# A change to a kernel

A Trainium2 kernel in Tile. Each change is traced through the code before it is run; then its result is given, and at the end why.

## The inputs

From the reference program:

~~~python
D_MODEL = 1024
BATCH = 1
SEQ = 256
DEPTH = 2
PLE_DIM = 256
N_ATTN_HEADS = 4
ATTN_HALF_DIM = 64
ATTN_V_DIM = 2 * ATTN_HALF_DIM
ATTN_WIDTH = N_ATTN_HEADS * 2 * ATTN_HALF_DIM
N_RWKV_HEADS = 8
RWKV_HEAD_DIM = 64
RWKV_WIDTH = N_RWKV_HEADS * RWKV_HEAD_DIM
DECAY_LORA = 64
AAA_LORA = 64
GATE_LORA = 128
RWKV_COLS = 3 * RWKV_WIDTH + DECAY_LORA + AAA_LORA + GATE_LORA
N_BRANCHES = 2
IN_COLS = 3 * ATTN_WIDTH + RWKV_COLS + N_BRANCHES * D_MODEL
D_FF = -(-8 * D_MODEL // (3 * 256)) * 256
NUM_BUCKETS = 32
MAX_DISTANCE = 128
Q_BLOCK = 128
NORM_EPS = 1e-6
SUBLN_EPS = 1e-5
GN_EPS = 64e-5
kernel_name = "hybrid_diffattn_rwkv7_gated_block"
_drawn_inputs = setup_inputs
def setup_inputs(seed: int = 0) -> dict:
    key = jax.random.key(seed)
    ks = iter(jax.random.split(key, 40))
    nrm = lambda shape, scale: jax.random.normal(next(ks), shape, jnp.float32) * scale
    gain = lambda shape: 1.0 + nrm(shape, 0.02)
    L, D = DEPTH, D_MODEL
    return {
        "x": nrm((BATCH, SEQ, D), 1.0),
        "p": nrm((DEPTH, BATCH, SEQ, PLE_DIM), 1.0),
        "rel_bias": nrm((NUM_BUCKETS, N_ATTN_HEADS, 2), 0.5),
        "norm_mix": gain((L, D)),
        "w_in": nrm((L, D, IN_COLS), D ** -0.5),
        "lam_q1": nrm((L, ATTN_HALF_DIM), 0.1),
        "lam_k1": nrm((L, ATTN_HALF_DIM), 0.1),
        "lam_q2": nrm((L, ATTN_HALF_DIM), 0.1),
        "lam_k2": nrm((L, ATTN_HALF_DIM), 0.1),
        "attn_subln": gain((L, ATTN_V_DIM)),
        "rwkv_mu": jax.random.uniform(next(ks), (L, RWKV_COLS), jnp.float32, 0.0, 1.0),
        "rwkv_w0": jax.random.uniform(next(ks), (L, RWKV_WIDTH), jnp.float32, -6.0, -1.0),
        "rwkv_w2": nrm((L, DECAY_LORA, RWKV_WIDTH), 0.1 * DECAY_LORA ** -0.5),
        "rwkv_a0": nrm((L, RWKV_WIDTH), 0.5),
        "rwkv_a2": nrm((L, AAA_LORA, RWKV_WIDTH), 0.5 * AAA_LORA ** -0.5),
        "rwkv_g2": nrm((L, GATE_LORA, RWKV_WIDTH), GATE_LORA ** -0.5),
        "rwkv_kk": 0.85 + nrm((L, RWKV_WIDTH), 0.05),
        "rwkv_ka": 1.0 + nrm((L, RWKV_WIDTH), 0.05),
        "rwkv_rk": nrm((L, N_RWKV_HEADS, RWKV_HEAD_DIM), 0.1),
        "rwkv_lnx_w": gain((L, RWKV_WIDTH)),
        "rwkv_lnx_b": nrm((L, RWKV_WIDTH), 0.02),
        "w_out_attn": nrm((L, ATTN_WIDTH, D), ATTN_WIDTH ** -0.5),
        "w_out_rwkv": nrm((L, RWKV_WIDTH, D), RWKV_WIDTH ** -0.5),
        "w_out": nrm((L, D, D), D ** -0.5),
        "norm_ffn": gain((L, D)),
        "w_ffn_gate": nrm((L, D, D_FF), D ** -0.5),
        "w_ffn_up": nrm((L, D, D_FF), D ** -0.5),
        "w_ffn_down": nrm((L, D_FF, D), D_FF ** -0.5),
        "norm_ple": gain((L, D)),
        "w_ple": nrm((L, PLE_DIM, D), PLE_DIM ** -0.5),
        "w_ple_gate": nrm((L, D, D), D ** -0.5),
        "norm_final": gain((D,)),
    }
def setup_inputs(seed=0):
    import zlib
    import numpy as np
    out = dict(_drawn_inputs(seed))
    spreads = {}
    factors = {'attn_subln': 5.231,
     'rwkv_w2': 8.0,
     'rwkv_kk': 3.964,
     'rwkv_ka': 2.772,
     'rwkv_lnx_w': 7.861,
     'rwkv_lnx_b': 6.96,
     'norm_ffn': 3.266,
     'norm_ple': 8.0,
     'norm_final': 2.887}
    for name, (base, spread) in spreads.items():
        noise = np.random.default_rng([zlib.crc32(name.encode()), seed]).standard_normal(out[name].shape)
        drawn = base * np.exp(spread * noise) if base else spread * noise
        out[name] = __import__('jax').numpy.asarray(drawn.astype(out[name].dtype))
    for name, factor in factors.items():
        out[name] = (out[name] * factor).astype(out[name].dtype)
    return out
~~~

## The kernel

This version passes the check below. Parts that the changes do not touch are left out, as marked.

~~~python
import math
from contextlib import ExitStack
import numpy as np
import concourse.bass as bass
import concourse.tile as tile
from concourse import mybir
from concourse._compat import with_exitstack
F32 = mybir.dt.float32
F32R = mybir.dt.float32r
I32 = mybir.dt.int32
AF = mybir.ActivationFunctionType
ALU = mybir.AluOpType
AX = mybir.AxisListType
P = 128
D = 1024
T = 256
L = 2
KT = D // P
DFF = 2816
NF = DFF // P
# ... lines 21 to 26 stand in the diff
K_ID, K_J, K_TRI, K_MG, K_M1, K_IND, K_BO, K_ONE, K_LT, K_GE, K_P0, K_P1, K_EYE = (
    0, 128, 256, 384, 512, 576, 578, 706, 834, 835, 836, 837, 838)
NCST = 838 + 256
def w_in_order():
    rw = [12 + i for i in (12, 13, 4, 5, 6, 7, 0, 1, 2, 3, 8, 9, 10, 11)]
    return rw, list(range(0, 8)), list(range(26, 42))
@with_exitstack
def trunk(ctx: ExitStack, tc: tile.TileContext, x_in, p_in, ws, par, lora, cst, fin, relb, onehot, out):
    nc = tc.nc
    V, A, G, PE = nc.vector, nc.scalar, nc.gpsimd, nc.tensor
    cp = ctx.enter_context(tc.tile_pool(name="cp", bufs=1))
    wp = ctx.enter_context(tc.tile_pool(name="wp", bufs=3))
    sp = ctx.enter_context(tc.tile_pool(name="sp", bufs=NSLOT))
    tp = ctx.enter_context(tc.tile_pool(name="tp", bufs=2))
    ps = ctx.enter_context(tc.tile_pool(name="ps", bufs=3, space=bass.MemoryType.PSUM))
    dp = ctx.enter_context(tc.tile_pool(name="dp", bufs=1, space=bass.MemoryType.DRAM))
    uid = [0]
    def nm(s):
        uid[0] += 1
        return f"{s}_{uid[0]}"
    def slot(shape, dt=F32, s="s"):
        return sp.tile(shape, dt, tag="s", name=nm(s))
    def slot8(shape, dt=F32, s="s8"):
        return sp.tile(shape, dt, tag="s8", bufs=3, name=nm(s))
    def small(shape, dt=F32, tag="sm", bufs=8):
        return tp.tile(shape, dt, tag=tag, bufs=bufs, name=nm(tag))
    def psmm():
        return ps.tile([P, 512], F32, tag="mm", bufs=3, name=nm("mm"))
    def psax():
        return ps.tile([P, 512], F32, tag="ax", bufs=5, name=nm("ax"))
    nblk = ws.shape[2] // P
    class Stream:
        def __init__(self, l):
            self.l, self.pos, self.made = l, 0, []
        def make(self):
# ... lines 62 to 71 stand in the diff
        def take(self, n):
            c, o = divmod(self.pos, BPC)
            assert o + n <= BPC
            while len(self.made) <= min(c + LEAD, (nblk - 1) // BPC):
                self.make()
            wh, wl = self.made[c]
            self.pos += n
            return wh[:, o * P:(o + n) * P], wl[:, o * P:(o + n) * P]
    def three(dst, lh, ll, rh, rl, first, last):
# ... lines 81 to 95 stand in the diff
    tri = cs[:, K_TRI:K_TRI + P]
    ind2 = cs[:, K_IND:K_IND + 2]
    bones = cs[:, K_BO:K_BO + P]
    ones = cs[:, K_ONE:K_ONE + P]
    pr = cp.tile([P, L, NPAR], F32, name="pr")
    nc.sync.dma_start(out=pr, in_=par.rearrange("l p n -> p l n"))
    gf = cp.tile([P, KT], F32, name="gf")
    nc.sync.dma_start(out=gf, in_=fin)
    xs = cp.tile([P, KT, T], F32, name="xs")
    for i in range(4):
        nc.sync.dma_start(out=xs[:, 2 * i:2 * i + 2], in_=x_in[:, 2 * i:2 * i + 2])
    def rsqrt(x, n):
        i = small([P, n], I32)
        V.tensor_scalar(out=i, in0=x.bitcast(I32), scalar1=1, scalar2=None, op0=ALU.logical_shift_right)
        y = small([P, n], I32)
        V.tensor_scalar(out=y, in0=i, scalar1=-1.0, scalar2=1597463007.0, op0=ALU.mult, op1=ALU.add)
        y = y.bitcast(F32)
        for _ in range(3):
            t = small([P, n])
            V.tensor_mul(t, y, y)
            u = small([P, n])
            V.scalar_tensor_tensor(out=u, in0=t, scalar=-0.5, in1=x, op0=ALU.mult, op1=ALU.mult)
            y2 = small([P, n])
            V.scalar_tensor_tensor(out=y2, in0=u, scalar=1.5, in1=y, op0=ALU.add, op1=ALU.mult)
            y = y2
        return y
    def rms_head(g8):
        acc = None
        hs = []
        for k in range(KT):
# ... lines 126 to 133 left out
            sq = tp.tile([P, T], F32, tag="t1", bufs=3, name=nm("sq"))
# ... lines 135 to 137 left out
            else:
                a2 = tp.tile([P, T], F32, tag="acc", bufs=2, name=nm("acc"))
                V.tensor_add(a2, acc, sq)
                acc = a2
        pt = psax()
        for tb in range(2):
            PE.matmul(pt[:, tb:tb + 1], acc[:, tb * P:(tb + 1) * P], ones[:, 0:1], start=True, stop=True)
        ms = small([P, 2])
        V.tensor_scalar(out=ms, in0=pt[:, 0:2], scalar1=1.0 / D, scalar2=1e-6, op0=ALU.mult, op1=ALU.add)
        y = rsqrt(ms, 2)
        rs = small([P, 2], tag="rs", bufs=2)
        V.tensor_copy(rs, y)
        R = tp.tile([P, 2, P], F32, tag="R", bufs=1, name=nm("R"))
        V.tensor_copy(R, rs.unsqueeze(2).broadcast_to([P, 2, P]))
        pb = psax()
        for tb in range(2):
            PE.matmul(pb[:, tb * P:(tb + 1) * P], R[:, tb], ident, start=True, stop=True)
        bc = tp.tile([P, T], F32, tag="bc", bufs=2, name=nm("bc"))
        V.tensor_copy(bc, pb[:, 0:T])
        return hs, rs, bc
    def over2(bc):
        return bc.unsqueeze(1).broadcast_to([P, 2, T])
    def split(src, scale, hi, lo):
        A.activation(hi, src, AF.Copy, scale=scale)
        V.scalar_tensor_tensor(out=lo, in0=src, scalar=scale, in1=hi.bitcast(F32),
                               op0=ALU.mult, op1=ALU.subtract)
    bias = cp.tile([P, 8, T], F32, name="bias")
    def make_bias():
        rb = slot([33, 8], F32, "rb")
        oh = slot([33, 384], F32, "oh")
# ... lines 168 to 176 left out
        for i in range(4):
            rev = slot([P, 2, T], F32, "rev")
            src = bass.AP(va.tensor, va.offset + 2 * i * 384, [[1, P], [384, 2], [1, T]])
            nc.sync.dma_start(out=rev, in_=src)
            pj = psax()
            PE.matmul(pj, cs[:, K_J:K_J + P], rev, start=True, stop=True)
            A.copy(bias[:, 2 * i:2 * i + 2], pj)
    def layer(l):
        st = Stream(l)
        pl = pr[:, l]
        rw, at, gt = w_in_order()
        lam_init = 0.8 - 0.6 * math.exp(-0.3 * l)
        lo_sb = cp.tile([P, 3, 512], F32, name=nm("lora"), tag="lora")
        nc.sync.dma_start(out=lo_sb, in_=lora[l])
        w2x, a2, g2 = lo_sb[0:65, 0], lo_sb[64:128, 1], lo_sb[:, 2]
        omu = small([P, 14], tag="omu", bufs=1)
        V.tensor_scalar(out=omu, in0=pl[:, C_MU:C_MU + 14], scalar1=-1.0, scalar2=1.0, op0=ALU.mult, op1=ALU.add)
# ... lines 194 to 197 left out
        oka = small([P, 4], tag="oka", bufs=1)
        V.tensor_scalar(out=oka, in0=pl[:, C_KA:C_KA + 4], scalar1=-0.5, scalar2=1.0, op0=ALU.mult, op1=ALU.add)
        hs, rs, bc = rms_head(pl[:, C_NM:C_NM + KT])
        lp = small([P, 2], tag="lp", bufs=1)
        V.tensor_mul(lp, pl[:, C_LAM:C_LAM + 4:2], pl[:, C_LAM + 1:C_LAM + 4:2])
        plm = psax()
        PE.matmul(plm[:, 0:2], ones, lp, start=True, stop=True)
        le = small([P, 2], tag="le", bufs=1)
        A.activation(le, plm[:, 0:2], AF.Exp)
# ... lines 207 to 247 stand in the diff
            for jj in range(2):
                for tb in range(2):
# ... lines 250 to 257 stand in the diff
            pa = psax()
            for jj in range(2):
                j = 2 * jp + jj
                PE.matmul(pa[:, jj * T:(jj + 1) * T], a2[:, j * P:(j + 1) * P], zl[64:128, 0], start=True, stop=True)
                A.activation(th[:, j], pa[:, jj * T:(jj + 1) * T], AF.Tanh, scale=0.5, bias=ha0[:, j:j + 1])
        kk = slot([P, 4, T], F32, "kk")
        kq = slot([P, 4, T], F32, "kq")
        for j in range(4):
            A.activation(kk[:, j], zk[:, j], AF.Copy, scale=pl[:, C_KK + j:C_KK + j + 1])
            V.tensor_scalar(out=kq[:, j], in0=th[:, j], scalar1=hka[:, j:j + 1], scalar2=oka[:, j:j + 1],
# ... lines 268 to 273 stand in the diff
                o = (j * 2 + tb) * 2
                PE.matmul(pss[:, o:o + 2], sqk[:, j, tb * P:(tb + 1) * P], ind2, start=True, stop=True)
        km = small([P, 16], tag="km", bufs=1)
        V.tensor_scalar(out=km, in0=pss[:, 0:16], scalar1=1e-24, scalar2=None, op0=ALU.max)
# ... lines 278 to 283 stand in the diff
            for jj in range(2):
                for tb in range(2):
                    o = ((2 * jp + jj) * 2 + tb) * 2
                    PE.matmul(pb[:, (jj * 2 + tb) * P:(jj * 2 + tb + 1) * P], KR[:, o:o + 2].rearrange("p a b -> p (a b)"),
                              ident, start=True, stop=True)
            V.tensor_mul(kn[:, 2 * jp:2 * jp + 2], kk[:, 2 * jp:2 * jp + 2], pb.rearrange("p (j t) -> p j t", j=2))
        kp = slot([P, 4, T], F32, "kp")
        V.tensor_mul(kp, zk, kq)
        def cj(ap):
# ... lines 293 to 299 stand in the diff
        V.scalar_tensor_tensor(out=nb, in0=th, scalar=1.0, in1=kn, op0=ALU.add, op1=ALU.mult)
        nbp = slot([P, 4, T], F32, "nbp")
        V.scalar_tensor_tensor(out=nbp, in0=nb, scalar=-0.5, in1=Pi, op0=ALU.mult, op1=ALU.mult)
        for ch in range(2):
            cc = slice(2 * ch, 2 * ch + 2)
# ... lines 305 to 314 stand in the diff
        G.memset(AT[64:128, :, 0:64], 0.0)
        mg = cs[:, K_MG:K_MG + P]
        for q in range(4):
            ch, q8 = q // 2, 4 * (q % 2)
            for e in range(2):
                h, oh = half[e], half[1 - e]
                pg = psax()
                for i in range(4):
                    PE.matmul(pg[:, i * P:(i + 1) * P], NK[h, 4 * q + i].rearrange("p a s -> p (a s)"),
                              RA[e][ch][h, q8 + i], start=True, stop=True)
                pg3 = pg.rearrange("p (i s) -> p i s", i=4)
                V.tensor_mul(AT[h, 4 * q:4 * q + 4, e * 64:(e + 1) * 64], pg3[h, :, 0:64],
                             mg[h, 0:64].unsqueeze(1).broadcast_to([64, 4, 64]))
                V.tensor_mul(RB[h, 4 * q:4 * q + 4], pg3[h, :, 64:128],
# ... lines 329 to 334 stand in the diff
        for ch in range(2):
            for e in range(2):
                h, oh = half[e], half[1 - e]
                pv = psax()
                for i in range(8):
                    c, j = divmod(8 * ch + i, 4)
                    PE.matmul(pv[oh, i * 64:(i + 1) * 64], zv[h, j, c * 64:(c + 1) * 64], ident[h, h],
# ... lines 342 to 354 left out
        for j in range(4):
            A.activation(rkc[:, j], rk[:, j], AF.Copy, scale=pl[:, C_RK + j:C_RK + j + 1])
        for jp in range(2):
            pb = psax()
            for jj in range(2):
                PE.matmul(pb[:, jj * T:(jj + 1) * T], bones, rkc[:, 2 * jp + jj], start=True, stop=True)
            V.tensor_mul(bo[:, 2 * jp:2 * jp + 2], zv[:, 2 * jp:2 * jp + 2], pb.rearrange("p (j t) -> p j t", j=2))
        def quad(t, q):
            h, sh = divmod(q, 2)
# ... lines 364 to 376 stand in the diff
            pd = tp.tile([P, 15, 15], F32, tag="pd", bufs=1, name=nm("pd"))
            V.tensor_mul(pd[:, 0:t, 0:t], DD[:, 0:t, 0:t].rearrange("p s c -> p c s"),
                         X[:, t:t + 1, 0:t].broadcast_to([P, t, t]))
            V.tensor_reduce(out=DD[:, t, 0:t], in_=pd[:, 0:t, 0:t], axis=AX.X, op=ALU.add)
        Ds = slot([P, 16, 64], F32, "Ds")
        Dt = slot([P, 16, 64], F32, "Dt")
# ... lines 383 to 393 stand in the diff
            G.memset(t_[0:64, :, 64:128], 0.0)
            G.memset(t_[64:128, :, 0:64], 0.0)
        m1 = cs[:, K_M1:K_M1 + 64]
        for ch in range(2):
            p8 = slice(8 * ch, 8 * ch + 8)
            pq = psax()
            for i in range(8):
                PE.matmul(pq[:, i * 64:(i + 1) * 64], AT[:, 8 * ch + i], Ds[:, 8 * ch + i], start=True, stop=True)
            pq3 = pq.rearrange("p (i s) -> p i s", i=8)
# ... lines 403 to 408 stand in the diff
            pt3 = pt.rearrange("p (i s) -> p i s", i=8)
            for e in range(2):
                h = half[e]
                V.tensor_add(T3[h, p8, h], pt3[h], Dt[h, p8])
        for e in range(2):
            G.memset(SV[e][half[e], 0:4], 0.0)
        yb = slot([P, 4, T], F32, "yb")
        lt, ge = cs[:, K_LT:K_LT + 1], cs[:, K_GE:K_GE + 1]
        def four(pt):
            return pt[:, 0:256].rearrange("p (j v) -> p j v", j=4)
        for c in range(4):
            ch, c8 = c // 2, 4 * (c % 2)
            c4 = slice(4 * c, 4 * c + 4)
            pz = psax()
            for j in range(4):
# ... lines 424 to 445 stand in the diff
                    for e in range(2):
                        PE.matmul(four(pS)[half[e], j], NT[e][:, 4 * c + j], UV[e][:, 4 * c + j], start=True, stop=True)
                S1 = tp.tile([P, 4, 64], F32, tag="S1", bufs=1, name=nm("S1"))
                n4 = slice(4 * c + 4, 4 * c + 8)
# ... lines 450 to 456 stand in the diff
            for cc in (c - 1, c):
                for e in range(2):
                    h = half[e]
                    for j in range(4):
# ... lines 461 to 468 stand in the diff
                V.scalar_tensor_tensor(out=yc[:, :, e], in0=mu[:, :, e:e + 1].broadcast_to([P, 4, 64]), scalar=1.0 / 64,
                                       in1=four(py[e]), op0=ALU.mult, op1=ALU.add)
            A.square(ys, yc)
            va = small([P, 8], tag="va", bufs=1)
            V.tensor_reduce(out=va, in_=ys.rearrange("p j e v -> p (j e) v"), axis=AX.X, op=ALU.add)
            V.tensor_scalar(out=va, in0=va, scalar1=1.0 / 64, scalar2=64e-5, op0=ALU.mult, op1=ALU.add)
# ... lines 475 to 480 stand in the diff
            for j in range(4):
                A.activation(yb[:, j, ch * P:(ch + 1) * P], pt[:, j * P:(j + 1) * P], AF.Identity,
                             scale=pl[:, C_LW + j:C_LW + j + 1], bias=pl[:, C_LB + j:C_LB + j + 1])
        V.tensor_add(yb, yb, bo)
        yg = slot([P, 4, T], F32, "yg")
        for jp in range(2):
            pgate = psax()
            for jj in range(2):
                j = 2 * jp + jj
                PE.matmul(pgate[:, jj * T:(jj + 1) * T], g2[:, j * P:(j + 1) * P], sg, start=True, stop=True)
            V.tensor_mul(yg[:, 2 * jp:2 * jp + 2], yb[:, 2 * jp:2 * jp + 2], pgate.rearrange("p (j t) -> p j t", j=2))
# ... lines 492 to 588 stand in the diff
            mh = slot([P, 4, T], F32R, "mh")
            ml = slot([P, 4, T], F32R, "ml")
            split(ta[i], 0.5, mh, ml)
            ms += [(mh[:, k], ml[:, k]) for k in range(4)]
        def residual(src, nk):
            for b in range(4):
                pm = psmm()
                for i in range(2):
                    product(pm[:, i * T:(i + 1) * T], st, src, nk)
                V.tensor_add(xs[:, 2 * b:2 * b + 2], xs[:, 2 * b:2 * b + 2], pm.rearrange("p (a t) -> p a t", a=2))
        residual(ms, KT)
        hs, rs, bc = rms_head(pl[:, C_NF:C_NF + KT])
        fs = []
        for f in range(NF):
            if f % 4 == 0:
                fh = slot([P, 4, T], F32R, "fh")
                fl = slot([P, 4, T], F32R, "fl")
# ... lines 606 to 612 stand in the diff
            V.scalar_tensor_tensor(out=t_, in0=t_, scalar=1.0, in1=gu[:, 0], op0=ALU.add, op1=ALU.mult)
            V.scalar_tensor_tensor(out=t_, in0=t_, scalar=0.5, in1=gu[:, 1], op0=ALU.mult, op1=ALU.mult)
            split(t_, 1.0, fh[:, f % 4], fl[:, f % 4])
            fs.append((fh[:, f % 4], fl[:, f % 4]))
        residual(fs, NF)
        pi = slot([P, 2, T], F32, "pi")
        nc.sync.dma_start(out=pi, in_=p_in[l])
        ph = slot([P, 2, T], F32R, "ph")
        pl_ = slot([P, 2, T], F32R, "pl")
        split(pi, 1.0, ph, pl_)
        pes = [(ph[:, k], pl_[:, k]) for k in range(2)]
        eh = [slot([P, 4, T], F32, "eh") for _ in range(2)]
        for b in range(4):
            pm = psmm()
            for i in range(2):
                product(pm[:, i * T:(i + 1) * T], st, pes, 2)
            A.activation(eh[b // 2][:, 2 * (b % 2):2 * (b % 2) + 2], pm.rearrange("p (a t) -> p a t", a=2),
                         AF.Copy, scale=0.5)
        hs, rs, bc = rms_head(pl[:, C_NP:C_NP + KT])
        for b in range(4):
# ... lines 633 to 639 stand in the diff
                                   op0=ALU.add, op1=ALU.mult)
            V.tensor_add(xs[:, 2 * b:2 * b + 2], xs[:, 2 * b:2 * b + 2], gu)
        assert st.pos == nblk
    make_bias()
    for l in range(L):
# ... lines 645 to 651 stand in the diff
        nc.sync.dma_start(out=out[:, 2 * b:2 * b + 2], in_=o)
def _blocks(w, cols=P):
    K, N = w.shape
    return w.reshape(K // P, P, N // cols, cols).transpose(1, 2, 0, 3)
def _stream(inp, l):
    wi = _blocks(inp["w_in"][l])
    rw, at, gt = w_in_order()
# ... lines 659 to 665 left out
def _params(inp, l):
    half = lambda v: np.concatenate([v, np.zeros_like(v)])[:, None]
# ... lines 668 to 679 left out
def _consts():
# ... lines 681 to 684 left out
    same = (i[:, None] // 64) == (i[None] // 64)
    c[:, K_TRI:K_TRI + P] = same & (i[:, None] <= i[None])
    s, t = (i % 64)[:, None], np.arange(64)[None]
    c[:, K_MG:K_MG + 64] = s < t
    c[:, K_MG + 64:K_MG + P] = s <= t
    c[:, K_M1:K_M1 + 64] = ((s // 16) % 2 == 1) & (t // 16 == s // 16 - 1)
    c[:, K_IND] = i < 64
    c[:, K_IND + 1] = i >= 64
    c[:, K_BO:K_BO + P] = same
    c[:, K_ONE:K_ONE + P] = 1.0
    c[:, K_LT] = (i % 64) < 32
    c[:, K_GE] = (i % 64) >= 32
    c[:, K_P0] = i % 2 == 0
    c[:, K_P1] = i % 2 == 1
    c[:, K_EYE:K_EYE + 256] = np.eye(16).reshape(1, 256)
    return c
def _onehot():
    d = 255 - np.arange(384)
    n = np.maximum(d, 0)
    nf = np.maximum(n, 16).astype(np.float32)
    large = 16 + (np.log(nf / np.float32(16)) / np.float32(math.log(128 / 16)) * np.float32(16)).astype(np.int32)
    b = np.where(n < 16, n, np.minimum(large, 31))
    b = np.where(d < 0, 32, b)
    o = np.zeros((33, 384), np.float32)
    o[b, np.arange(384)] = 1.0
    return o
def kernel(**inputs):
# ... lines 712 to 727 left out
    for k in arrays:
        arrays[k] = np.ascontiguousarray(arrays[k], dtype=np.float32)
        args.append(nc.dram_tensor(k, arrays[k].shape, F32, kind="ExternalInput").ap())
    args.append(nc.dram_tensor("out", (P, KT, T), F32, kind="ExternalOutput").ap())
# ... lines 732 to 736 left out
~~~

## The check

Each version is built for the chip and then run in the instruction-level simulator with its race detector on. The run must end, and the outputs must be finite and agree with the reference within bounds. A version can fail by a data race, a semaphore race, a deadlock, NaN or inf, wrong values, a read of memory that it has not written, or a refusal by the build. The simulator fills memory that was never written with NaN and refuses most reads of bytes that still belong to an earlier tile. Tile gives a tile its slot at its first write; tiles of one tag take their slots in the order in which the code first writes them, while other ready work may be reordered; a deadlock over slots is found when the kernel is built.

## Change 1, to the kernel above

~~~diff
--- before.py
+++ after.py
@@ -21,6 +21,7 @@
 BPC = 8
 NSLOT = 22
 LEAD = 2
+FILL = 1.5
 C_NM, C_NF, C_NP, C_MU, C_A0, C_KK, C_KA, C_LW, C_LB, C_RK, C_SL, C_LAM = (
     0, 8, 16, 24, 38, 42, 46, 50, 54, 58, 62, 63)
 NPAR = 67
@@ -62,10 +63,10 @@
             i = len(self.made)
             lo = i * BPC
             n = min(BPC, nblk - lo) * P
-            raw = wp.tile([P, BPC * P], F32, tag="raw", bufs=5, name=nm("raw"))
+            raw = wp.tile([P, BPC * P], F32, tag="raw", bufs=6, name=nm("raw"))
             nc.sync.dma_start(out=raw[:, :n], in_=ws[self.l, :, lo * P:lo * P + n])
             wh = wp.tile([P, BPC * P], F32R, tag="wh", bufs=3, name=nm("wh"))
-            wl = wp.tile([P, BPC * P], F32R, tag="wl", bufs=3, name=nm("wl"))
+            wl = raw.bitcast(F32R)
             A.copy(wh[:, :n], raw[:, :n])
             V.tensor_sub(wl[:, :n], raw[:, :n], wh[:, :n].bitcast(F32))
             self.made.append((wh, wl))
@@ -81,15 +82,24 @@
         PE.matmul(dst, lh, rh, start=first, stop=False)
         PE.matmul(dst, lh, rl, start=False, stop=False)
         PE.matmul(dst, ll, rh, start=False, stop=last)
-    def product(dst, st, hs, nk):
+    def product_g(dst, st, hs, nk):
         k = 0
         while k < nk:
-            n = min(nk - k, BPC - st.pos % BPC)
+            n = min(nk - k, BPC - st.pos % BPC, 4)
             wh, wl = st.take(n)
             for i in range(n):
                 three(dst, wh[:, i * P:(i + 1) * P], wl[:, i * P:(i + 1) * P],
                       hs[k][0], hs[k][1], k == 0, k == nk - 1)
                 k += 1
+            yield 0.33 * n
+    def product(dst, st, hs, nk):
+        for _ in product_g(dst, st, hs, nk):
+            pass
+    def bank_g(st, src, nk):
+        pm = psmm()
+        for i in range(2):
+            yield from product_g(pm[:, i * T:(i + 1) * T], st, src, nk)
+        return pm.rearrange("p (a t) -> p a t", a=2)
     cs = cp.tile([P, NCST], F32, name="cs")
     nc.sync.dma_start(out=cs, in_=cst)
     ident = cs[:, K_ID:K_ID + P]
@@ -207,41 +217,170 @@
         lam = small([P, 1], tag="lam", bufs=1)
         V.scalar_tensor_tensor(out=lam, in0=le[:, 0:1], scalar=lam_init, in1=le[:, 1:2],
                                op0=ALU.add, op1=ALU.subtract)
+        half = [slice(0, 64), slice(64, 128)]
         zl = slot([P, 2, T], F32, "zl")
         zk = slot([P, 4, T], F32, "zk")
         zr = slot([P, 4, T], F32, "zr")
         zv = slot([P, 4, T], F32, "zv")
-        dest = [(zl, 0), (zk, 0), (zk, 2), (zr, 0), (zr, 2), (zv, 0), (zv, 2)]
-        for b in range(7):
-            pm = psmm()
-            for i in range(2):
-                product(pm[:, i * T:(i + 1) * T], st, hs, KT)
-            zp = tp.tile([P, 2, T + 1], F32, tag="g2", bufs=2, name=nm("zp"))
+        qk = [slot([P, 4, T], F32, "q"), slot([P, 4, T], F32, "k")]
+        vt = slot([P, 2, 512], F32, "vt")
+        oh_ = slot([P, 4, T], F32R, "oh")
+        ol_ = slot([P, 4, T], F32R, "ol")
+        ta = []
+        done = set()
+        def shift_bank(b):
+            pm = yield from bank_g(st, hs, KT)
+            zp = tp.tile([P, 2, T + 1], F32, tag="g2", bufs=3, name=nm("zp"))
             G.memset(zp[:, :, 0:1], 0.0)
-            V.tensor_mul(zp[:, :, 1:T + 1], pm.rearrange("p (a t) -> p a t", a=2), over2(bc))
+            V.tensor_mul(zp[:, :, 1:T + 1], pm, over2(bc))
             for i in range(2):
                 m = rw[2 * b + i] - 12
                 zb = tp.tile([P, T], F32, tag="t1", bufs=3, name=nm("zb"))
                 A.activation(zb, zp[:, i, 1:T + 1], AF.Copy, scale=omu[:, m:m + 1])
-                t_, o_ = dest[b]
+                t_, o_ = [(zl, 0), (zk, 0), (zk, 2), (zr, 0), (zr, 2), (zv, 0), (zv, 2)][b]
                 V.scalar_tensor_tensor(out=t_[:, o_ + i], in0=zp[:, i, 0:T],
                                        scalar=pl[:, C_MU + m:C_MU + m + 1], in1=zb,
                                        op0=ALU.mult, op1=ALU.add)
+            done.add(b)
+        def gate_bank(b):
+            if b % 2 == 0:
+                ta.append(slot([P, 4, T], F32, "ta"))
+            pm = yield from bank_g(st, hs, KT)
+            d_ = ta[b // 2][:, 2 * (b % 2):2 * (b % 2) + 2]
+            V.tensor_mul(d_, pm, over2(bc))
+            A.activation(d_, d_, AF.Tanh, scale=0.5)
+        oa = slot([P, 2, 4, P], F32, "oa")
+        osum = small([P, 2, 4], tag="os", bufs=1)
+        def scores(hd):
+            e_ = tp.tile([P, 2, 384], F32, tag="e", bufs=1, name=nm("e"))
+            for c in range(2):
+                hh = half[c]
+                pc = psax()
+                PE.matmul(pc[:, 0:256], qk[0][hh, hd, P:T], qk[1][hh, hd], start=True, stop=True)
+                PE.matmul(pc[:, 256:384], qk[0][hh, hd, 0:P], qk[1][hh, hd, 0:P], start=True, stop=True)
+                b_ = bias[:, 2 * hd + c]
+                V.tensor_add(e_[:, c, 0:256], pc[:, 0:256], b_)
+                V.tensor_add(e_[:, c, 256:384], pc[:, 256:384], b_[:, P:T])
+            mx = small([P, 2, 2])
+            V.tensor_reduce(out=mx[:, 0], in_=e_[:, :, 0:256], axis=AX.X, op=ALU.max, negate=True)
+            V.tensor_reduce(out=mx[:, 1], in_=e_[:, :, 256:384], axis=AX.X, op=ALU.max, negate=True)
+            sm = small([P, 2, 2])
+            for b, ks in ((0, slice(0, 256)), (1, slice(256, 384))):
+                for c in range(2):
+                    A.activation(e_[:, c, ks], e_[:, c, ks], AF.Exp, bias=mx[:, b, c:c + 1], accum_out=sm[:, b, c:c + 1])
+            rc = small([P, 2, 2])
+            V.reciprocal(rc, sm)
+            V.tensor_scalar_mul(rc[:, :, 1:2], rc[:, :, 1:2], lam)
+            W_ = tp.tile([P, 384], F32, tag="W", bufs=1, name=nm("W"))
+            for b, ks in ((0, slice(0, 256)), (1, slice(256, 384))):
+                A.activation(e_[:, 1, ks], e_[:, 1, ks], AF.Copy, scale=rc[:, b, 1:2])
+                V.scalar_tensor_tensor(out=W_[:, ks], in0=e_[:, 0, ks], scalar=rc[:, b, 0:1], in1=e_[:, 1, ks],
+                                       op0=ALU.mult, op1=ALU.subtract)
+            return W_
+        def weighted(hd, W_):
+            pt = psax()
+            for i in range(3):
+                PE.transpose(pt[:, i * P:(i + 1) * P], W_[:, i * P:(i + 1) * P], ident)
+            WT = tp.tile([P, 384], F32, tag="WT", bufs=1, name=nm("WT"))
+            A.copy(WT, pt[:, 0:384])
+            yield 0.4
+            yield -1.0
+            pav = psax()
+            vh = slice(hd * P, (hd + 1) * P)
+            PE.matmul(pav[:, 0:P], WT[:, 256:384], vt[:, 0, vh], start=True, stop=True)
+            PE.matmul(pav[:, P:T], WT[:, 0:128], vt[:, 0, vh], start=True, stop=False)
+            PE.matmul(pav[:, P:T], WT[:, 128:256], vt[:, 1, vh], start=False, stop=True)
+            A.copy(oa[:, :, hd], pav[:, 0:T].rearrange("p (b v) -> p b v", b=2))
+            for tb in range(2):
+                junk = tp.tile([P, P], F32, tag="junk", bufs=1, name=nm("junk"))
+                A.activation(junk, pav[:, tb * P:(tb + 1) * P], AF.Square, accum_out=osum[:, tb, hd:hd + 1])
+        def attention_tail():
+            V.tensor_scalar(out=osum, in0=osum, scalar1=1.0 / P, scalar2=1e-5, op0=ALU.mult, op1=ALU.add)
+            orr = rsqrt(osum.rearrange("p a b -> p (a b)"), 8)
+            oa8 = oa.rearrange("p b h v -> p (b h) v")
+            V.tensor_mul(oa8, oa8, orr.unsqueeze(2).broadcast_to([P, 8, P]))
+            yield -3.0
+            sl = small([P, 1], tag="sl", bufs=1)
+            V.tensor_scalar_mul(sl, pl[:, C_SL:C_SL + 1], 1.0 - lam_init)
+            for tb in range(2):
+                pt = psax()
+                for hd in range(4):
+                    PE.transpose(pt[:, hd * P:(hd + 1) * P], oa[:, tb, hd], ident)
+                tk = slice(tb * P, (tb + 1) * P)
+                split(pt.rearrange("p (h t) -> p h t", h=4), sl, oh_[:, :, tk], ol_[:, :, tk])
+                yield 0.5
+        def branch_bank(g_, b, src):
+            pm = yield from bank_g(st, src, 4)
+            d_ = ta[g_ + b // 2][:, 2 * (b % 2):2 * (b % 2) + 2]
+            V.scalar_tensor_tensor(out=d_, in0=d_, scalar=1.0, in1=pm, op0=ALU.add, op1=ALU.mult)
+        def main_g():
+            for b in range(7):
+                yield from shift_bank(b)
+            for b in range(4):
+                pm = yield from bank_g(st, hs, KT)
+                V.scalar_tensor_tensor(out=qk[b // 2][:, 2 * (b % 2):2 * (b % 2) + 2], in0=pm,
+                                       scalar=0.125 if b < 2 else 1.0, in1=over2(bc), op0=ALU.mult, op1=ALU.mult)
+            pv2 = [psmm(), psmm()]
+            for k in range(KT):
+                wh, wl = st.take(4)
+                for tb in range(2):
+                    tk = slice(tb * P, (tb + 1) * P)
+                    PE.matmul(pv2[tb], hs[k][0][:, tk], wh, start=k == 0, stop=False)
+                    PE.matmul(pv2[tb], hs[k][1][:, tk], wh, start=False, stop=False)
+                    PE.matmul(pv2[tb], hs[k][0][:, tk], wl, start=False, stop=k == KT - 1)
+                yield 1.3
+            for tb in range(2):
+                A.activation(vt[:, tb], pv2[tb], AF.Copy, scale=rs[:, tb:tb + 1])
+            side = {}
+            for b in range(8):
+                if b < 4:
+                    side[b] = scores(b)
+                    yield 1.3
+                gb = gate_bank(b)
+                yield from gb
+                if b < 4:
+                    yield from weighted(b, side[b])
+                if b == 4:
+                    yield from attention_tail()
+            oas = [(oh_[:, k], ol_[:, k]) for k in range(4)]
+            for b in range(4):
+                yield from branch_bank(0, b, oas)
+        main = main_g()
+        state = {"end": False}
+        def advance():
+            try:
+                return next(main)
+            except StopIteration:
+                state["end"] = True
+                return 1e9
+        def need(b):
+            while b not in done:
+                advance()
+        credit = [0.0]
+        def fill(t):
+            credit[0] += t
+            while credit[0] > 0 and not state["end"]:
+                w_ = advance()
+                if w_ > 0:
+                    credit[0] -= w_
+        F_ = FILL
+        need(0)
         tw = slot([65, T], F32, "tw")
         G.memset(tw[64:65], 1.0)
         A.activation(tw[0:64], zl[0:64, 0], AF.Tanh)
-        sg = slot([P, T], F32, "sg")
+        sg = tp.tile([P, T], F32, tag="sg", bufs=1, name=nm("sg"))
         A.activation(sg, zl[:, 1], AF.Tanh, scale=0.5)
         V.tensor_scalar(out=sg, in0=sg, scalar1=0.5, scalar2=0.5, op0=ALU.mult, op1=ALU.add)
         ld = slot([P, 2, 512], F32, "ld")
+        need(1)
         for tb in range(2):
             pu = psax()
             PE.matmul(pu, tw[:, tb * P:(tb + 1) * P], w2x, start=True, stop=True)
             A.activation(ld[:, tb], pu, AF.Tanh, scale=0.5)
         ce = -0.5 * math.exp(-0.5)
         V.tensor_scalar(out=ld, in0=ld, scalar1=ce, scalar2=ce, op0=ALU.mult, op1=ALU.add)
-        Pp = tp.tile([P, 4, 4, 65], F32, tag="Pp", bufs=1, name=nm("Pp"))
-        G.memset(Pp[:, :, :, 0:1], 1.0)
+        need(2)
+        Pd = slot([P, 4, T], F32, "Pd")
         Pi = slot([P, 4, T], F32, "Pi")
         for jp in range(2):
             pc = psax()
@@ -250,8 +389,7 @@
                     j = 2 * jp + jj
                     PE.matmul(pc[:, jj * T + tb * P:jj * T + (tb + 1) * P],
                               ld[:, tb, j * P:(j + 1) * P], tri, start=True, stop=True)
-            A.activation(Pp[:, 2 * jp:2 * jp + 2, :, 1:65],
-                         pc.rearrange("p (j c t) -> p j c t", j=2, c=4), AF.Exp)
+            A.activation(Pd[:, 2 * jp:2 * jp + 2], pc.rearrange("p (j t) -> p j t", j=2), AF.Exp)
             A.activation(Pi[:, 2 * jp:2 * jp + 2], pc.rearrange("p (j t) -> p j t", j=2), AF.Exp, scale=-1.0)
         th = slot([P, 4, T], F32, "th")
         for jp in range(2):
@@ -268,6 +406,7 @@
                             op0=ALU.mult, op1=ALU.add)
         sqk = slot([P, 4, T], F32, "sqk")
         A.square(sqk, kk)
+        need(3)
         pss = psax()
         for j in range(4):
             for tb in range(2):
@@ -278,6 +417,7 @@
         ky = rsqrt(km, 16)
         KR = slot([P, 16, 64], F32, "KR")
         V.tensor_copy(KR, ky.unsqueeze(2).broadcast_to([P, 16, 64]))
+        need(4)
         kn = slot([P, 4, T], F32, "kn")
         for jp in range(2):
             pb = psax()
@@ -293,7 +433,6 @@
             return ap.rearrange("p j (c t) -> p j c t", c=4)
         RA = [[slot([P, 8, P], F32, "RA") for _ in range(2)] for _ in range(2)]
         NK = slot8([P, 16, 2, 64], F32, "NK")
-        half = [slice(0, 64), slice(64, 128)]
         def pj(t8):
             return t8.rearrange("p (c j) n -> p j c n", j=4)
         nb = slot([P, 4, T], F32, "nb")
@@ -305,10 +444,15 @@
             p8 = slice(8 * ch, 8 * ch + 8)
             for e in range(2):
                 h = half[e]
-                V.tensor_mul(pj(RA[e][ch][h, :, 0:64]), cj(kn)[h, :, cc], Pp[h, :, cc, 0:64])
+                ra = pj(RA[e][ch][h, :, 0:64])
+                G.tensor_copy(ra[:, :, :, 0:1], cj(kn)[h, :, cc, 0:1])
+                V.tensor_mul(ra[:, :, :, 1:64], cj(kn)[h, :, cc, 1:64], cj(Pd)[h, :, cc, 0:63])
                 A.copy(pj(NK[h, p8, e]), cj(nbp)[h, :, cc])
                 V.tensor_mul(pj(NK[h, p8, 1 - e]), cj(kp)[h, :, cc], cj(Pi)[h, :, cc])
-                V.tensor_mul(pj(RA[e][ch][h, :, 64:128]), cj(zr)[h, :, cc], Pp[h, :, cc, 1:65])
+                V.tensor_mul(pj(RA[e][ch][h, :, 64:128]), cj(zr)[h, :, cc], cj(Pd)[h, :, cc])
+        need(6)
+        PC = small([P, 4, 4], tag="PC", bufs=1)
+        G.tensor_copy(PC.unsqueeze(3), cj(Pd)[:, :, :, 63:64])
         AT = slot8([P, 16, P], F32, "AT")
         RB = slot([P, 16, 64], F32, "RB")
         G.memset(AT[0:64, :, 64:128], 0.0)
@@ -329,6 +473,7 @@
                              mg[h, 64:128].unsqueeze(1).broadcast_to([64, 4, 64]))
                 V.tensor_mul(RA[e][ch][oh, q8:q8 + 4], pg3[oh],
                              mg[oh].unsqueeze(1).broadcast_to([64, 4, P]))
+                fill(0.5 * F_)
         SV = [slot([P, 16, 64], F32, "SV") for _ in range(2)]
         UV = [slot([P, 16, 64], F32, "UV") for _ in range(2)]
         NT = [slot([P, 16, 64], F32, "NT") for _ in range(2)]
@@ -364,13 +509,13 @@
             o = sh * 32 if t.shape[2] == 64 else h * 64 + sh * 32
             return t[32 * q:32 * q + 32, :, o:o + 32].rearrange("q p (b j) -> q j p b", b=2)
         p0, p1 = cs[:, K_P0:K_P0 + 1], cs[:, K_P1:K_P1 + 1]
-        dti = slot([P, 16, 32], F32, "dti")
+        dti = tp.tile([P, 16, 32], F32, tag="g2", bufs=3, name=nm("dti"))
         for q in range(4):
             V.transpose(dti[32 * q:32 * q + 32], quad(AT, q))
-        X = slot([P, 16, 16], F32, "X")
+        X = tp.tile([P, 16, 16], F32, tag="X", bufs=1, name=nm("X"))
         V.tensor_scalar_mul(X, dti[:, :, 0:16], p0)
         V.scalar_tensor_tensor(out=X, in0=dti[:, :, 16:32], scalar=p1, in1=X, op0=ALU.mult, op1=ALU.add)
-        DD = slot([P, 16, 16], F32, "DD")
+        DD = tp.tile([P, 16, 16], F32, tag="DD", bufs=1, name=nm("DD"))
         V.tensor_copy(DD, cs[:, K_EYE:K_EYE + 256].rearrange("p (a b) -> p a b", a=16))
         V.tensor_copy(DD[:, 1, 0:1], X[:, 1, 0:1])
         for t in range(2, 16):
@@ -383,11 +528,12 @@
         G.memset(Ds, 0.0)
         G.memset(Dt, 0.0)
         for tile_, src in ((Dt, DD), (Ds, DD.rearrange("p t s -> p s t"))):
-            ex = slot([P, 16, 32], F32, "ex")
+            ex = tp.tile([P, 16, 32], F32, tag="g2", bufs=3, name=nm("ex"))
             V.tensor_scalar_mul(ex[:, :, 0:16], src, p0)
             V.tensor_scalar_mul(ex[:, :, 16:32], src, p1)
             for q in range(4):
                 V.transpose(quad(tile_, q), ex[32 * q:32 * q + 32])
+        fill(18 * F_)
         Q1 = slot8([P, 16, P], F32, "Q1")
         T3 = slot8([P, 16, P], F32, "T3")
         for t_ in (Q1, T3):
@@ -403,6 +549,7 @@
             for e in range(2):
                 h = half[e]
                 V.tensor_mul(Q1[h, p8, h], pq3[h], m1[h].unsqueeze(1).broadcast_to([64, 8, 64]))
+            fill(1.4 * F_)
             pt = psax()
             for i in range(8):
                 PE.matmul(pt[:, i * 64:(i + 1) * 64], Q1[:, 8 * ch + i], Dt[:, 8 * ch + i], start=True, stop=True)
@@ -424,22 +571,26 @@
                 for e in range(2):
                     PE.matmul(four(pz)[half[e], j], RA[e][ch][:, c8 + j, 0:64], SV[e][:, 4 * c + j], start=True, stop=True)
             Z = tp.tile([P, 4, 64], F32, tag="Z", bufs=2, name=nm("Z"))
-            V.tensor_copy(Z, four(pz))
+            A.copy(Z, four(pz))
+            fill(0.8 * F_)
             pw = psax()
             for j in range(4):
                 PE.matmul(four(pw)[:, j], T3[:, 4 * c + j], Z[:, j], start=True, stop=True)
             W = tp.tile([P, 4, 64], F32, tag="W", bufs=1, name=nm("W"))
             A.activation(W, four(pw), AF.Copy, scale=lt)
+            fill(0.8 * F_)
             pw2 = psax()
             for j in range(4):
                 PE.matmul(four(pw2)[:, j], AT[:, 4 * c + j], W[:, j], start=True, stop=True)
             Z2 = tp.tile([P, 4, 64], F32, tag="Z2", bufs=1, name=nm("Z2"))
             V.scalar_tensor_tensor(out=Z2, in0=four(pw2), scalar=ge, in1=Z, op0=ALU.mult, op1=ALU.add)
+            fill(0.8 * F_)
             pu = psax()
             for j in range(4):
                 PE.matmul(four(pu)[:, j], T3[:, 4 * c + j], Z2[:, j], start=True, stop=True)
-            for e in range(2):
-                V.tensor_copy(UV[e][half[e], c4], four(pu)[half[e]])
+            V.tensor_copy(UV[0][half[0], c4], four(pu)[half[0]])
+            A.copy(UV[1][half[1], c4], four(pu)[half[1]])
+            fill(0.8 * F_)
             if c < 3:
                 pS = psax()
                 for j in range(4):
@@ -450,7 +601,8 @@
                 for e in range(2):
                     h = half[e]
                     V.tensor_add(S1[h], four(pS)[h], SV[e][h, c4])
-                    V.tensor_mul(SV[e][h, n4], S1[h], Pp[h, :, c, 64:65].broadcast_to([64, 4, 64]))
+                    V.tensor_mul(SV[e][h, n4], S1[h], PC[h, :, c:c + 1].broadcast_to([64, 4, 64]))
+                fill(1.6 * F_)
             if c % 2 == 0:
                 continue
             py = [psax(), psax()]
@@ -461,8 +613,8 @@
                         dst = four(py[e])[half[cc % 2], j]
                         PE.matmul(dst, RA[e][ch][:, 4 * (cc % 2) + j, 64:128], SV[e][:, 4 * cc + j], start=True, stop=False)
                         PE.matmul(dst, RB[h, 4 * cc + j], UV[e][h, 4 * cc + j], start=False, stop=True)
-            yc = slot([P, 4, 2, 64], F32, "yc")
-            ys = slot([P, 4, 2, 64], F32, "ys")
+            yc = tp.tile([P, 4, 2, 64], F32, tag="g2", bufs=3, name=nm("yc"))
+            ys = tp.tile([P, 4, 2, 64], F32, tag="g2", bufs=3, name=nm("ys"))
             mu = small([P, 4, 2], tag="mu", bufs=1)
             for e in range(2):
                 V.tensor_reduce(out=mu[:, :, e], in_=four(py[e]), axis=AX.X, op=ALU.add, negate=True)
@@ -475,6 +627,7 @@
             yr = rsqrt(va, 8)
             V.tensor_mul(yc.rearrange("p j e v -> p (j e) v"), yc.rearrange("p j e v -> p (j e) v"),
                          yr.unsqueeze(2).broadcast_to([P, 8, 64]))
+            fill(6 * F_)
             pt = psax()
             for j in range(4):
                 PE.transpose(pt[:, j * P:(j + 1) * P], yc[:, j].rearrange("p e v -> p (e v)"), ident)
@@ -492,97 +645,11 @@
         yh = slot([P, 4, T], F32R, "yh")
         yl = slot([P, 4, T], F32R, "yl")
         split(yg, 1.0, yh, yl)
-        qk = [slot([P, 4, T], F32, "q"), slot([P, 4, T], F32, "k")]
+        fill(1e6)
+        yrs = [(yh[:, k], yl[:, k]) for k in range(4)]
         for b in range(4):
-            pm = psmm()
-            for i in range(2):
-                product(pm[:, i * T:(i + 1) * T], st, hs, KT)
-            V.scalar_tensor_tensor(out=qk[b // 2][:, 2 * (b % 2):2 * (b % 2) + 2], in0=pm.rearrange("p (a t) -> p a t", a=2),
-                                   scalar=0.125 if b < 2 else 1.0, in1=over2(bc), op0=ALU.mult, op1=ALU.mult)
-        vt = slot([P, 2, 512], F32, "vt")
-        pv2 = [psmm(), psmm()]
-        for k in range(KT):
-            wh, wl = st.take(4)
-            for tb in range(2):
-                tk = slice(tb * P, (tb + 1) * P)
-                PE.matmul(pv2[tb], hs[k][0][:, tk], wh, start=k == 0, stop=False)
-                PE.matmul(pv2[tb], hs[k][1][:, tk], wh, start=False, stop=False)
-                PE.matmul(pv2[tb], hs[k][0][:, tk], wl, start=False, stop=k == KT - 1)
-        for tb in range(2):
-            A.activation(vt[:, tb], pv2[tb], AF.Copy, scale=rs[:, tb:tb + 1])
-        oa = slot([P, 2, 4, P], F32, "oa")
-        osum = small([P, 2, 4], tag="os", bufs=1)
-        for hd in range(4):
-            e_ = slot([P, 2, 384], F32, "e")
-            for c in range(2):
-                hh = half[c]
-                pc = psax()
-                PE.matmul(pc[:, 0:256], qk[0][hh, hd, P:T], qk[1][hh, hd], start=True, stop=True)
-                PE.matmul(pc[:, 256:384], qk[0][hh, hd, 0:P], qk[1][hh, hd, 0:P], start=True, stop=True)
-                b_ = bias[:, 2 * hd + c]
-                V.tensor_add(e_[:, c, 0:256], pc[:, 0:256], b_)
-                V.tensor_add(e_[:, c, 256:384], pc[:, 256:384], b_[:, P:T])
-            mx = small([P, 2, 2])
-            V.tensor_reduce(out=mx[:, 0], in_=e_[:, :, 0:256], axis=AX.X, op=ALU.max, negate=True)
-            V.tensor_reduce(out=mx[:, 1], in_=e_[:, :, 256:384], axis=AX.X, op=ALU.max, negate=True)
-            sm = small([P, 2, 2])
-            for b, ks in ((0, slice(0, 256)), (1, slice(256, 384))):
-                for c in range(2):
-                    A.activation(e_[:, c, ks], e_[:, c, ks], AF.Exp, bias=mx[:, b, c:c + 1], accum_out=sm[:, b, c:c + 1])
-            rc = small([P, 2, 2])
-            V.reciprocal(rc, sm)
-            V.tensor_scalar_mul(rc[:, :, 1:2], rc[:, :, 1:2], lam)
-            W_ = slot([P, 384], F32, "W")
-            for b, ks in ((0, slice(0, 256)), (1, slice(256, 384))):
-                V.tensor_scalar_mul(e_[:, 1, ks], e_[:, 1, ks], rc[:, b, 1:2])
-                V.scalar_tensor_tensor(out=W_[:, ks], in0=e_[:, 0, ks], scalar=rc[:, b, 0:1], in1=e_[:, 1, ks],
-                                       op0=ALU.mult, op1=ALU.subtract)
-            pt = psax()
-            for i in range(3):
-                PE.transpose(pt[:, i * P:(i + 1) * P], W_[:, i * P:(i + 1) * P], ident)
-            WT = slot([P, 384], F32, "WT")
-            A.copy(WT, pt[:, 0:384])
-            pav = psax()
-            vh = slice(hd * P, (hd + 1) * P)
-            PE.matmul(pav[:, 0:P], WT[:, 256:384], vt[:, 0, vh], start=True, stop=True)
-            PE.matmul(pav[:, P:T], WT[:, 0:128], vt[:, 0, vh], start=True, stop=False)
-            PE.matmul(pav[:, P:T], WT[:, 128:256], vt[:, 1, vh], start=False, stop=True)
-            V.tensor_copy(oa[:, :, hd], pav[:, 0:T].rearrange("p (b v) -> p b v", b=2))
-            for tb in range(2):
-                junk = tp.tile([P, P], F32, tag="junk", bufs=1, name=nm("junk"))
-                A.activation(junk, pav[:, tb * P:(tb + 1) * P], AF.Square, accum_out=osum[:, tb, hd:hd + 1])
-        V.tensor_scalar(out=osum, in0=osum, scalar1=1.0 / P, scalar2=1e-5, op0=ALU.mult, op1=ALU.add)
-        orr = rsqrt(osum.rearrange("p a b -> p (a b)"), 8)
-        oa8 = oa.rearrange("p b h v -> p (b h) v")
-        V.tensor_mul(oa8, oa8, orr.unsqueeze(2).broadcast_to([P, 8, P]))
-        sl = small([P, 1], tag="sl", bufs=1)
-        V.tensor_scalar_mul(sl, pl[:, C_SL:C_SL + 1], 1.0 - lam_init)
-        oh_ = slot([P, 4, T], F32R, "oh")
-        ol_ = slot([P, 4, T], F32R, "ol")
-        for tb in range(2):
-            pt = psax()
-            for hd in range(4):
-                PE.transpose(pt[:, hd * P:(hd + 1) * P], oa[:, tb, hd], ident)
-            tk = slice(tb * P, (tb + 1) * P)
-            split(pt.rearrange("p (h t) -> p h t", h=4), sl, oh_[:, :, tk], ol_[:, :, tk])
-        ta = [slot([P, 4, T], F32, "ta") for _ in range(4)]
-        for b in range(8):
-            pm = psmm()
-            for i in range(2):
-                product(pm[:, i * T:(i + 1) * T], st, hs, KT)
-            d_ = ta[b // 2][:, 2 * (b % 2):2 * (b % 2) + 2]
-            V.tensor_mul(d_, pm.rearrange("p (a t) -> p a t", a=2), over2(bc))
-            A.activation(d_, d_, AF.Tanh, scale=0.5)
-        oas = [(oh_[:, k], ol_[:, k]) for k in range(4)]
-        yrs = [(yh[:, k], yl[:, k]) for k in range(4)]
-        for g_, src in ((0, oas), (2, yrs)):
-            for b in range(4):
-                pm = psmm()
-                for i in range(2):
-                    product(pm[:, i * T:(i + 1) * T], st, src, 4)
-                d_ = ta[g_ + b // 2][:, 2 * (b % 2):2 * (b % 2) + 2]
-                V.scalar_tensor_tensor(out=d_, in0=d_, scalar=1.0, in1=pm.rearrange("p (a t) -> p a t", a=2),
-                                       op0=ALU.add, op1=ALU.mult)
+            for _ in branch_bank(2, b, yrs):
+                pass
         ms = []
         for i in range(2):
             V.tensor_add(ta[i], ta[i], ta[2 + i])
@@ -606,7 +673,7 @@
             pm = psmm()
             for i in range(2):
                 product(pm[:, i * T:(i + 1) * T], st, hs, KT)
-            gu = tp.tile([P, 2, T], F32, tag="g2", bufs=2, name=nm("gu"))
+            gu = tp.tile([P, 2, T], F32, tag="g2", bufs=3, name=nm("gu"))
             V.tensor_mul(gu, pm.rearrange("p (a t) -> p a t", a=2), over2(bc))
             t_ = tp.tile([P, T], F32, tag="t1", bufs=3, name=nm("ft"))
             A.activation(t_, gu[:, 0], AF.Tanh, scale=0.5)
@@ -633,7 +700,7 @@
             pm = psmm()
             for i in range(2):
                 product(pm[:, i * T:(i + 1) * T], st, hs, KT)
-            gu = tp.tile([P, 2, T], F32, tag="g2", bufs=2, name=nm("gu"))
+            gu = tp.tile([P, 2, T], F32, tag="g2", bufs=3, name=nm("gu"))
             V.tensor_mul(gu, pm.rearrange("p (a t) -> p a t", a=2), over2(bc))
             A.activation(gu, gu, AF.Tanh, scale=0.5)
             V.scalar_tensor_tensor(out=gu, in0=gu, scalar=1.0, in1=eh[b // 2][:, 2 * (b % 2):2 * (b % 2) + 2],
@@ -645,7 +712,7 @@
         layer(l)
     _, rs, bc = rms_head(None)
     for b in range(4):
-        o = tp.tile([P, 2, T], F32, tag="g2", bufs=2, name=nm("o"))
+        o = tp.tile([P, 2, T], F32, tag="g2", bufs=3, name=nm("o"))
         for i in range(2):
             k = 2 * b + i
             V.scalar_tensor_tensor(out=o[:, i], in0=xs[:, k], scalar=gf[:, k:k + 1], in1=bc, op0=ALU.mult, op1=ALU.mult)
~~~

### Trace

1. The hunks, in order.
- `FILL = 1.5` is a new constant.
- `raw` goes from 5 to 6 buffers, and `wl` becomes `raw.bitcast(F32R)`.
- `product` becomes a generator with chunks of at most 4 blocks; `bank_g` is added around it (tag `mm`).
- The projections, attention, gates and attention branch move into `main_g`, advanced by `need` and `fill`. Tags touched include `s`, `mm`, `ax`, `g2` (2 to 3 buffers), and single buffers `e`, `W`, `WT` for attention.
- `sg`, `X` and `DD` leave tag `s` for `tp`; `dti`, `ex`, `yc` and `ys` go to `g2`.
- `Pp` gives way to `Pd` in tag `s` and `PC`, a small tile.
- `need(k)` calls enter the preparation, and `fill(...)` calls enter the scan.
- Z's copy and half of the UV copies move to A. The old sequential attention and gate blocks go, and the final branch runs on `yrs`.

2. Weight stream. `A.copy(wh, raw)` reads raw, then `V.tensor_sub(wl, raw, wh)` writes the same bytes elementwise. Could the subtraction overwrite raw before A reads it? It reads `wh`, A's output, so it follows the copy. Source and destination are the same addresses with no shift, so each element is read before it is replaced. The matmuls then read `wl`. This closes.

3. Space. In bytes per partition: `wl` minus 12288, `raw` plus 4096, `Pp` minus 4160, `g2` plus 2056, `e` 3072, `W` from 1024 to 1536 (plus 512), `WT` 1536, `sg`, `X`, `DD` 1024 each, `PC` 64. The sum is about minus 2040, apart from padding. No growth needs a total.

4. `Pd` against `Pp`. Pp column 0 was 1.0, and columns 1 to 64 were the exponentials. The new `ra[..., 0:1]` takes kn directly, and columns 1:64 take `kn[1:64]*Pd[0:63]`, which matches `Pp[0:64]`. The second half uses all of Pd, matching `Pp[1:65]`. `PC` takes column 63, matching `Pp[..., 64]`. G reads and writes SBUF only. The values are equal.

5. Availability of shift banks. `zl` is read after `need(0)`. `zk` (banks 1, 2) is first read at `kk`, after `need(2)`. `zr` (banks 3, 4) is first read in RA, after `need(4)`. `zv` (banks 5, 6) is read at `pv`, after `need(6)`. Each write therefore stands in front of its read. The weight order is also unchanged: rw, q/k, v, then gates, then attention branch, then rwkv branch. The old code took the gates after attention, but attention takes no blocks, so `st` yields the same blocks.

6. The new interleaving and single-buffer tags. In `scores`: `W_ = tp.tile([P, 384], F32, tag="W", bufs=1, ...)`. In the scan: `W = tp.tile([P, 4, 64], F32, tag="W", bufs=1, ...)`. Both are in pool `tp`, tag `W`, one slot. Is a scan `W` first written while a `W_` is still live? `W_` is written in `scores(b)`, and its last readers are the three `PE.transpose` calls in `weighted(b)`, after a whole gate bank. The generator's position must be counted.

7. Costs. A KT bank is 2 x 8 blocks in chunks of 4, so four yields of 1.32, total 5.28. `need(6)` ends after `done.add(6)`, with the generator stopped at the first yield of q/k bank 0. From there the cumulative cost is:
- 15 yields of q/k: 19.8;
- eight V yields of 1.3: 30.2;
- `scores(0)`: 31.5;
- gate bank 0: 32.82, 34.14, 35.46, 36.78;
- `weighted(0)` transposes, yield 0.4: 37.18;
- yield -1.0, which takes no credit; then pav and `scores(1)`: 38.48;
- gate bank 1: up to 43.76, and only then the `weighted(1)` transposes.

8. Credit. The q/e loop calls `fill(0.75)` eight times: 6. `fill(18*1.5)` brings 33, and the generator stands at 34.14. The two `fill(2.1)` calls bring 35.1 (position 35.46) and 37.2. At 36.78 credit remains, and at 37.18 there is still 0.02, so `scores(1)` runs and the position is 38.48. Chunk c = 0 starts: `pz`, `Z`, then `fill(1.2)` gives 38.4, which is below 38.48, so the generator does not move. Next the code issues `pw` and `A.activation(W, four(pw), ...)`. At that point `W_` of head 1 is written, and its transposes have not been traced.

9. Does reordering rescue this? The scan `W` needs the only `W` slot, so it must follow the `weighted(1)` transposes. Those are ready work in principle, but they write `pt = psax()`, tag `ax`. The code order of first writes in `ax` is `pw`, `pw2`, `pu`, `pS`, later tiles, and `pt` of `weighted(1)` after them. `pw2`'s first write is `PE.matmul(four(pw2)[:, j], AT[...], W[:, j], ...)`, which reads `W`. So `pt` cannot be first written before `pw2`, `pw2` waits for `W`, `W` waits for release of `W_`, and that waits for the transposes into `pt`. The cycle closes however many of the five `ax` banks are free.

10. Does it depend on the fine 0.02 margin? If the position were 37.18 at the end of the Q1 loop, the next `fill(1.2)`, ahead of the first `W`, would run `scores(1)` and stop at 38.48, still ahead of the `weighted(1)` transposes. The gap from `scores` to transposes spans 6.58 of every 6.98 units. The next `W` (c = 1) comes after four more fills and one of 2.4 in c = 0, so the pattern recurs. The old code wrote its `W_` in tag `s`, after the scan, and had no such overlap.

11. Other places. `e` is last read in `scores` itself, and `WT` is consumed after the same generator's next yield with no second user of its tag. `g2` tiles written by `shift_bank` end with their bank, before `dti`. `Z` is read by `Z2`, and A may read PSUM. `vt` is written before the first `weighted`. None of these comes ahead of step 9.

12. Forecast. Values, operands and space hold as traced. The shared one-slot tag `W` across two interleaved strands gives a wait cycle through the `ax` order, independent of timing. The kernel build should report a slot deadlock before any simulation.

Verdict before the run: it deadlocks (chance of passing: 4 in 100).

### Result

The version deadlocked.

~~~text
DeadlockException: Deadlock detected!
Tile sl_1178_7658 (needed by I-7659, InstTensorScalarPtr from kernel.py::304) is waiting for a slot of tag 'sl' of pool 'tp' (bufs=1); all of that tag's slots are held by sl_386_2153.
Tile lora_805_5619 (needed by I-5620, InstDMACopy from kernel.py::200) is waiting for a slot of tag 'lora' of pool 'cp' (bufs=1); all of that tag's slots are held by lora_13_114.
Tile W_285_1606 (needed by I-1607, InstActivation from kernel.py::580) is waiting for a slot of tag 'W' of pool 'tp' (bufs=1); all of that tag's slots are held by W_279_1571.
Tile mm_427_2413 (needed by I-2419, InstMatmult from kernel.py::82) is waiting for a slot of tag 'mm' of pool 'ps' (bufs=3); all of that tag's slots are held by mm_363_2034, mm_390_2176, mm_402_2270.
Tile wh_431_2445 (needed by I-2446, InstTensorCopy from kernel.py::70) is waiting for a slot of tag 'wh' of pool 'wp' (bufs=3); all of that tag's slots are held by wh_404_2273, wh_409_2316, wh_429_2416.
Tile raw_445_2560 (needed by I-2561, InstDMACopy from kernel.py::67) is waiting for a slot of tag 'raw' of pool 'wp' (bufs=6); all of that tag's slots are held by raw_403_2271, raw_408_2314, raw_428_2414, raw_430_2443, raw_433_2475, raw_442_2529.
If the tiles on a line above must be live at the same time, raise bufs= for their tag or give some of them another tag.
  line 799, in kernel: with tile.TileContext(nc) as tc:
~~~

## Trying a fix

Steps 6 to 9 found this fault. W_285_1606 is the scan's W, needed by I-1607; W_279_1571, the holder of the one slot of tag 'W', is head 1's W_. A repair can give the two strands separate slots, whatever the fill position.

~~~diff
--- before.py
+++ after.py
@@ -272,5 +272,5 @@
             V.reciprocal(rc, sm)
             V.tensor_scalar_mul(rc[:, :, 1:2], rc[:, :, 1:2], lam)
-            W_ = tp.tile([P, 384], F32, tag="W", bufs=1, name=nm("W"))
+            W_ = tp.tile([P, 384], F32, tag="Wa", bufs=1, name=nm("Wa"))
             for b, ks in ((0, slice(0, 256)), (1, slice(256, 384))):
                 A.activation(e_[:, 1, ks], e_[:, 1, ks], AF.Copy, scale=rc[:, b, 1:2])
~~~

Each W_ is transposed before the next scores call, and each scan W is read before the next chunk, so one slot per tag suffices. The split adds 1024 bytes to step 3's sum, leaving about minus 1016. The main risk is tag 's': with hs likely taking four slots, the count reaches exactly 22 when oa is written beside Dt, and again at the second ta. One more live tile hidden in a left-out line could deadlock. Chance of passing: 80 in 100.

The patched version was refused by the build.

~~~text
DOES NOT COMPILE: [INTERNAL_ERROR] [NCC_INLA001] Unhandled exception with message: === BIR verification failed ===
Reason: Instruction output is consumed by FP32r matmult I-247 but is not rounded to FP32r
Instruction: I-231
Opcode: DMACopy
Instruction Source: (DMACopy: I-231)Source Kernel "kernel:"File "kernel.py",line 67
Output index: 0
Argument AP:
Access Pattern: [[1024,128],[1,1024]]
Offset: 0
Memory Location: {raw_70_230}@SB<0,44000>(128x4096)#Internal DebugInfo: <raw_70_230||[128, 1024]>
[cut]
~~~

### A second try, on top of the first

The slot deadlock is gone, and the build now refuses something that it hid; the first cause stands. The message, cut at its end, names the DMACopy of line 67, which writes raw_70_230 as plain F32, while FP32r matmult I-247 consumes that location. The order is DMA into raw, `A.copy` into `wh`, `V.tensor_sub` into `wl`, matmuls on `wl`. Change 1's `wl = raw.bitcast(F32R)` makes `wl` those same bytes, so the verifier counts the DMA among the writers and finds it unrounded, although the subtraction replaces the bytes. Step 2 judged only the order. A repair can give `wl` its own F32R tile, written by the subtraction alone. A raw tile then ends at its split, so three raw and three wl buffers take the place of six raw buffers.

~~~diff
--- before.py
+++ after.py
@@ -64,8 +64,8 @@
             lo = i * BPC
             n = min(BPC, nblk - lo) * P
-            raw = wp.tile([P, BPC * P], F32, tag="raw", bufs=6, name=nm("raw"))
+            raw = wp.tile([P, BPC * P], F32, tag="raw", bufs=3, name=nm("raw"))
             nc.sync.dma_start(out=raw[:, :n], in_=ws[self.l, :, lo * P:lo * P + n])
             wh = wp.tile([P, BPC * P], F32R, tag="wh", bufs=3, name=nm("wh"))
-            wl = raw.bitcast(F32R)
+            wl = wp.tile([P, BPC * P], F32R, tag="wl", bufs=3, name=nm("wl"))
             A.copy(wh[:, :n], raw[:, :n])
             V.tensor_sub(wl[:, :n], raw[:, :n], wh[:, :n].bitcast(F32))
~~~

The FP32r matmuls then read only tiles whose writers give F32R, as in the kernel before change 1. Pool wp keeps 36864 bytes: 3 raw, 3 wh and 3 wl of 4096 each, so space is unchanged. With LEAD at 2, three chunks are live at most, which wh already satisfied, and raw is free after the subtraction. Tag 's' has passed the slot check. What remains is a race or a value error that the build refusal hid. Chance of passing: 88 in 100.

The patched version passed the check.

The run confirms that the two edits together build and pass; the patched version was not run on a chip. Both faults are cured. The second edit mends no wrong value: `V.tensor_sub` wrote the same values into raw's bytes before the matmuls read them, so that edit answers the verifier's rule. The patch gives up `wl` in raw's bytes and the raise of `raw` from 5 to 6 buffers, leaving 3; that count was not tested alone. "Step 2 judged only the order" is false: it also checked that source and destination addresses coincide. The first forecast's count of 22 rests partly on left-out lines.

## Why change 1 failed

Two rules decide the case. By the check's description, tiles of one tag are first written in code order, so the transposes' `ax` tile cannot overtake that of `pw2`. No message prints this link, so it is likely rather than shown. The clash over the one slot of tag `W` is shown: the message names both tiles, and with the first edit alone the build no longer reports a slot deadlock. Before the change, `W_` was a `slot` tile traced after the scan, and could not hold up the scan's `W`.

The second rule comes from the build's verifier, in the first try's result: the output of a DMA from a kernel input that an FP32r matmul consumes must be rounded to FP32r. It named the plain F32 load as such an output, although `V.tensor_sub` rewrites the bytes between load and matmul. Before the change, `wl` had a tag of its own and no DMA wrote it. With `wl` back in its own tile, the build accepts the kernel.

On a chip. The build stops while the instructions are being ordered, so no program exists and nothing reaches a chip.

The trace in hindsight. The forecast of a slot deadlock was right, and steps 6 to 9 decided it. The recount agrees: credit 37.2 against 37.18, then 38.4 against 38.48.

Step 2 ended too early. Its order holds, but it did not ask which instructions write the bytes that an FP32r matmul reads, so step 12's claim that the operands hold was wrong. The deadlock hid this until the first try.

One slip decided nothing. Step 9 puts "later tiles" between `pS` and the `pt` of `weighted(1)`; credit reaches 44.4 in the last fill of c = 0, past 43.76, so no other `ax` tile comes between.

To carry over. When sequential code becomes a generator advanced inside another strand, list every tag that both strands use, with its `bufs`. For each, check whether live tiles can hold all its slots across a yield while the other strand's next first write of that tag stands ahead of the code that releases one of them. When a tile is reused in place under another dtype, also list every writer of its bytes, the loading DMA included, and check each against what the final reader demands.
